# A change to a kernel

A Trainium2 kernel in raw Bass. Each change is traced through the code before it is run; then its result is given, and at the end why.

## The inputs

From the reference program:

~~~python
D_MODEL = 1024
BATCH = 1
SEQ = 1024
DEPTH = 1
DEC_BATCH = 1
DEC_SEQ = 64
PAST_LEN = 1024
CHUNK = 64
N_PAST_CHUNKS = 8
ATTN_REACH = N_PAST_CHUNKS * CHUNK
BAND = (N_PAST_CHUNKS + 1) * CHUNK
N_HEADS_A = 8
HEAD_DIM_A = 64
D_ATTN = N_HEADS_A * HEAD_DIM_A
REL_CLIP = 256
N_REL = 2 * REL_CLIP + 1
ATTN_SCALE = HEAD_DIM_A ** -0.5
N_HEADS_B = 4
DK_B = 128
DV_B = 128
D_RNN = N_HEADS_B * DK_B
IN_WIDTHS = (D_ATTN, D_ATTN, D_ATTN, D_RNN, D_RNN, D_RNN, D_RNN, D_MODEL, D_MODEL)
D_IN = sum(IN_WIDTHS)
IN_SPLITS = tuple(sum(IN_WIDTHS[:i + 1]) for i in range(len(IN_WIDTHS) - 1))
PEER_HEADS = 8
N_KEYS = 128
N_EXPERTS = N_KEYS * N_KEYS
PEER_HALF = 128
PEER_TOPK = 16
PEER_BLOCK = 128
EPS = 1e-6
kernel_name = 'streaming_hybrid_bandattn_hgrn2_peer'
_drawn_inputs = setup_inputs
def setup_inputs(seed: int = 0) -> dict:
    key = jax.random.key(seed)
    ks = jax.random.split(key, 20)
    def nrm(k, shape, scale):
        return jax.random.normal(k, shape, jnp.float32) * scale
    a_len = min(ATTN_REACH, PAST_LEN)
    return {
        'x_prompt': nrm(ks[0], (BATCH, SEQ, D_MODEL), 1.0),
        'x_sample': nrm(ks[1], (DEC_BATCH, DEC_SEQ, D_MODEL), 1.0),
        'cache_attn_k': nrm(ks[2], (DEPTH, DEC_BATCH, a_len, N_HEADS_A, HEAD_DIM_A), 1.0),
        'cache_attn_v': nrm(ks[3], (DEPTH, DEC_BATCH, a_len, N_HEADS_A, HEAD_DIM_A), 1.0),
        'state_hgrn': nrm(ks[4], (DEPTH, DEC_BATCH, N_HEADS_B, DK_B, DV_B), 0.5),
        'norm_mix': 1.0 + nrm(ks[5], (DEPTH, D_MODEL), 0.05),
        'w_in': nrm(ks[6], (DEPTH, D_MODEL, D_IN), D_MODEL ** -0.5),
        'rel_bias': nrm(ks[7], (DEPTH, N_HEADS_A, N_REL), 0.2),
        'lb_logits': nrm(ks[8], (DEPTH + 1, D_RNN), 0.1),
        'hgrn_norm': 1.0 + nrm(ks[9], (DEPTH, N_HEADS_B, DV_B), 0.05),
        'w_branch_a': nrm(ks[10], (DEPTH, D_ATTN, D_MODEL), D_ATTN ** -0.5),
        'w_branch_b': nrm(ks[11], (DEPTH, D_RNN, D_MODEL), D_RNN ** -0.5),
        'w_out': nrm(ks[12], (DEPTH, D_MODEL, D_MODEL), D_MODEL ** -0.5),
        'norm_ffn': 1.0 + nrm(ks[13], (DEPTH, D_MODEL), 0.05),
        'peer_query': nrm(ks[14], (DEPTH, D_MODEL, PEER_HEADS * 2 * PEER_HALF), D_MODEL ** -0.5),
        'peer_subkeys': nrm(ks[15], (DEPTH, 2, PEER_HEADS, N_KEYS, PEER_HALF), PEER_HALF ** -0.5),
        'peer_u': nrm(ks[16], (DEPTH, N_EXPERTS, D_MODEL), D_MODEL ** -0.5),
        'peer_v': nrm(ks[17], (DEPTH, N_EXPERTS, D_MODEL), PEER_HEADS ** -0.5),
        'norm_final': 1.0 + nrm(ks[18], (D_MODEL,), 0.05),
    }
def setup_inputs(seed=0):
    import zlib
    import numpy as np
    out = dict(_drawn_inputs(seed))
    spreads = {}
    factors = {'rel_bias': 3.104}
    for name, (base, spread) in spreads.items():
        noise = np.random.default_rng([zlib.crc32(name.encode()), seed]).standard_normal(out[name].shape)
        drawn = base * np.exp(spread * noise) if base else spread * noise
        out[name] = jnp.asarray(drawn.astype(out[name].dtype))
    for name, factor in factors.items():
        out[name] = (out[name] * factor).astype(out[name].dtype)
    return out
~~~

## The kernel

This version passes the check below. Parts that the changes do not touch are left out, as marked.

~~~python
from contextlib import ExitStack
import concourse.bass as bass
from concourse import mybir
F32 = mybir.dt.float32
U32 = mybir.dt.uint32
ALU = mybir.AluOpType
ACT = mybir.ActivationFunctionType
AX = mybir.AxisListType.X
P = 128
D = 1024
DK = D // P
SEQ = 1024
DEC = 64
CH = 64
HA = 8
DA = 512
CB = DA // P
HB = 4
EPS = 1e-6
NREL = 513
CLIP = 256
REACH = 512
WIN = 640
SCALE = 64 ** -0.5
NEG = -1e30
LOWEST = -3.0e38
NEXP = 16384
PH = 8
TOPK = 16
NL = 6
LEVELS = [32, 16, 8, 4, 2, 1]
SAMPLE = 8
GROUPS = [[(0, 128, 0)], [(1, 128, 0), (2, 128, 128)], [(3, 128, 0), (4, 128, 128)],
          [(5, 128, 0), (6, 128, 128)], [(SAMPLE, 64, 0), (7, 128, 64)]]
NG = len(GROUPS)
NT = sum(len(g) for g in GROUPS)
WG = 256
MOST = max(len(g) for g in GROUPS)
SG = [g for g in range(NG) if any(t[0] == SAMPLE for t in GROUPS[g])][0]
KV = 6
NW = 3
R = 14
ND = 6
LISTS = 4
ALL_ON_PE = "IF"
NONE_ON_PE = ""
def width(g):
    return sum(t[1] for t in GROUPS[g])
def heads_in(tid):
    return PH // 2 if tid == SAMPLE else PH
TILES = [t for g in GROUPS for t in g]
HEAD = [(tn, h) for tn, t in enumerate(TILES) for h in range(heads_in(t[0]))]
FIRST = [HEAD.index((tn, 0)) for tn in range(NT)]
HEADS = len(HEAD)
def last_head(q):
    return q + 1 == HEADS or HEAD[q + 1][1] == 0
def tiles_to(g):
    return sum(len(t) for t in GROUPS[:g])
def slices(g):
    nt = len(GROUPS[g])
    nh = sum(heads_in(t[0]) for t in GROUPS[g])
    a = [6.0, 2.5, 0.5, 1.5, 0.5, 3.0] + [2.0] * nt
    b = [1.7] * (8 + 2 * nt) + [2.0]
    c = [1.8] * (2 * (HA * nt + 3))
    d = [1.5] + [1.3] * 16 + [0.5]
    e = [1.7] * (8 + 4 * nt) + [0.5]
    f = ([2.5, 2.5, 3.0, 4.5, 2.0] + [2.3, 1.5, 1.2, 2.0] * HB + [1.0, 0.5, 2.0, 1.5]) * nt
    gg = [1.3] * 16 + [0.5]
    h = [1.7] * (4 * nt) + [0.5, 2.5, 0.5, 1.5, 3.0] + [1.5] * nt
    before = [(s, x) for s, costs in zip("ABCDEFGHI", (a, b, c, d, e, f, gg, h, [4.0])) for x in costs]
    return before + [("I", 1.5)] * (6 * nh), len(before) + 6
def units():
    out = []
    ended = {}
    for m in range(HEADS + 2):
        now = []
        for k in range(TOPK):
            now.append(("R", m, k))
            if k == 2 and 1 <= m <= HEADS:
                now.append(("G", m - 1, 0))
            if k == 9 and 1 <= m <= HEADS:
                now.append(("W", m - 1, 0))
        if m >= 2 and last_head(m - 2):
            now.append(("S", HEAD[m - 2][0], 0))
            ended[HEAD[m - 2][0]] = m
        for tn, last in ended.items():
            if m - last < 3:
                now.append(("F", tn, m - last))
        out.append(now)
    out.append([("F", NT - 1, 1), ("F", NT - 1, 2)])
    return out
def order():
    work = units()
    for stage, _ in slices(0)[0][:slices(0)[1]]:
        yield 0, stage, None
    m = 0
    for g in range(NG):
        todo = [(g, stage, c) for stage, c in slices(g)[0][slices(g)[1]:]]
        if g + 1 < NG:
            todo += [(g + 1, stage, c) for stage, c in slices(g + 1)[0][:slices(g + 1)[1]]]
        last = m + sum(heads_in(t[0]) for t in GROUPS[g])
        items = [it for now in work[m:last] for it in now]
        total = sum(c for _, _, c in todo) * (1 if g + 1 < NG else 2.5)
        spent = at = 0
        for n, it in enumerate(items):
            while at < len(todo) and spent <= total * n / len(items):
                yield todo[at][0], todo[at][1], None
                spent += todo[at][2]
                at += 1
            yield None, None, it
        for q, stage, _ in todo[at:]:
            yield q, stage, None
        m = last
    for now in work[m:]:
        for it in now:
            yield None, None, it
def split_rows():
    out = [[] for _ in range(HEADS)]
    stage = ""
    left = len(slices(NG - 1)[0])
    for g, s, it in order():
        if it is None:
            stage = s
            left -= g == NG - 1
        elif it[0] == "R" and it[1] >= 2:
            every = stage in ALL_ON_PE and left > 0
# ... lines 127 to 129 left out
ON_PE = split_rows()
# ... lines 131 to 143 left out
def weights_at():
    pe = [(q + 2, k) for q in range(HEADS) for k in ON_PE[q]]
    out = {}
    for n, (m, k) in enumerate(pe):
        out.setdefault(max(pe[max(0, n - 4)], (m - 1, 10)), []).append((m - 2, k))
    return out
def interleave(mix, unit):
    steps = {}
    for g, _, it in order():
        if it is None:
            if g not in steps:
                steps[g] = mix(g)
            next(steps[g])
        else:
            unit(*it)
    for left in steps.values():
        for _ in left:
            raise AssertionError("slices are left")
def plan_projections():
    blocks, products = [], []
    def add(g, stage, w, nk, c0, nc_, kind, what):
        b = len(blocks)
        blocks.append((w, nk, c0, nc_))
        if kind == "fm":
            for s in range(nc_ // P):
                products.append((g, stage, b, "fm", what, c0 // P + s, s, None))
        else:
            for ti in range(len(GROUPS[g])):
                products.append((g, stage, b, "tm", what, c0, 0, ti))
# ... lines 173 to 202 left out
def build(nc, x_prompt, x_sample, cache_k, cache_v, state_in, norm_mix, w_in, rel_bias, lb_logits,
# ... lines 204 to 212 left out
    for n, pr in enumerate(products):
        by_stage.setdefault((pr[0], pr[1]), []).append(n)
    att = [(g, h, ti) for g in range(NG) for h in range(HA) for ti in range(len(GROUPS[g]))]
    att_no = {s: n for n, s in enumerate(att)}
    tile_no = {(g, ti): n for n, (g, ti) in enumerate((g, ti) for g in range(NG) for ti in range(len(GROUPS[g])))}
    norm_no = {}
    for g in range(NG):
        for s in "AH":
            for ti in range(len(GROUPS[g])):
                norm_no[g, s, ti] = len(norm_no)
    norm_batch = {(g, s): 2 * g + n for g in range(NG) for n, s in enumerate("AH")}
    top_no = {}
    for g in range(NG):
        for ti in range(len(GROUPS[g])):
            for h in range(heads_in(GROUPS[g][ti][0])):
                top_no[g, ti, h] = len(top_no)
    rows_in, taken = row_table()
    diag_at = weights_at()
    made_to = [sum(len(ON_PE[p]) for p in range(q + 1)) for q in range(HEADS)]
    pe_of = [[taken["v", q, k][2] for q in range(HEADS) if HEAD[q][0] == tn for k in ON_PE[q]] for tn in range(NT)]
    h_scr = nc.dram_tensor("h_scr", (SEQ + DEC, D), F32, kind="Internal").ap()
    rel_line = nc.dram_tensor("rel_line", (HA, 768), F32, kind="Internal").ap()
    rel_scr = nc.dram_tensor("rel_scr", (HA, P, WIN), F32, kind="Internal").ap()
    sk_scr = nc.dram_tensor("sk_scr", (P, 16 * P), F32, kind="Internal").ap()
    xn_scr = nc.dram_tensor("xn_scr", (SEQ + DEC, D), F32, kind="Internal").ap()
    def rows_of(ap_prompt, ap_sample, tid):
        return ap_sample if tid == SAMPLE else ap_prompt[tid * P:(tid + 1) * P, :]
    with ExitStack() as ctx:
        def sb(name, shape, dt=F32):
            return ctx.enter_context(nc.sbuf_tensor(name, shape, dt))
        def sem(name):
            return ctx.enter_context(nc.semaphore(name))
        PS = ctx.enter_context(nc.psum_tensor("PS", [P, 8, 512], F32))
# ... lines 246 to 248 left out
        gain_mix = sb("gain_mix", [P, DK])
        lbl = sb("lbl", [P, 2, HB])
        lb = sb("lb", [P, HB])
        one_lb = sb("one_lb", [P, HB])
        iota16 = sb("iota16", [P, TOPK])
        restart = sb("restart", [P, WG])
        xnT = sb("xnT", [P, DK, WG])
        kT = sb("kT", [P, CB, KV * P])
        v = sb("v", [P, KV, DA])
        T12 = sb("T12", [P, 2, MOST, DA])
        T1 = T12[:, 0]
        T2 = T12[:, 1]
        skT = T12[:, :, :, :].rearrange("p a b c -> p (a b c)")[:, 0:2048]
        wring = sb("wring", [P, NW, 2048])
        S_tile = sb("S_tile", [P, HB, 2, P])
        S_mid = sb("S_mid", [P, HB, P])
        ss = sb("ss", [P, 8])
        rstd = sb("rstd", [P, 8])
        idx = sb("idx", [P, LISTS * P], U32)
        gates = sb("gates", [P, LISTS * P])
        arena = sb("arena", [P, 20 * WG + 7680])
        ring = sb("ring", [P, R, D])
        xt = sb("xt", [P, 2, D])
        acc = sb("acc", [P, 2, D])
        diag = sb("diag", [P, ND, P])
        hid = sb("hid", [P, 2, TOPK])
        glu = sb("glu", [P, 2, TOPK])
        wk = sb("wk", [P, 2, TOPK])
        esum = sb("esum", [P, 2])
        erstd = sb("erstd", [P, 2])
        def cut(ap, *shape):
            names = "abcd"[:len(shape)]
            if len(shape) == 1:
                return ap
            return ap.rearrange(f"p ({' '.join(names)}) -> p {' '.join(names)}", **dict(zip(names, shape)))
        def part(at, *shape):
            n = 1
            for k in shape:
                n *= k
            return cut(arena[:, 20 * WG + at:20 * WG + at + n], *shape)
        M = cut(arena[:, 0:8 * WG], DK, WG)
        Q = cut(arena[:, 8 * WG:12 * WG], CB, WG)
        K2 = cut(arena[:, 12 * WG:16 * WG], CB, WG)
        Q2 = cut(arena[:, 16 * WG:20 * WG], CB, WG)
        kC = cut(arena[:, 0:2048], CB, 4 * P)
        vC = cut(arena[:, 12 * WG:12 * WG + 2048], 4, DA)
        kS = sb("kS", [P, CB, DEC])
        vS = sb("vS", [P, DA])
        hx = part(2 * D, 2, D)
        xn = part(4 * D, 2, D)
        gain_ffn = part(6 * D, D)
        kc = part(0, 4, DA)
        bias = part(6144, 2, WIN)
        gain_hgrn = part(5120, DA)
        sc = part(0, 2, WIN)
        pt = part(2 * WIN, 2, WIN)
        nmax = part(4 * WIN, 4)
        rsum = part(4 * WIN + 4, 4)
        rinv = part(4 * WIN + 8, 4)
        sg = part(0, DK, WG)
        E = part(0, NL + 1, HB, P)
        Lq = part(3584, NL, P)
        Lk = part(4352, NL, P)
        Am = part(5120, NL + 1, P)
        attnT = part(6016, 2, P)
        ecum = part(6272, HB, P)
        kdT = part(6784, P)
        ob = part(6912, HB, P)
        ssq = part(7424, HB)
        rsq = part(7428, HB)
        elast = part(7432, HB, 2)
        junk = part(7440, P)
        qp = part(0, 2 * PH, WG)
        s1 = part(5120, 2, 2, P)
        s2 = part(5888, 2, P)
        comb = part(6144, TOPK, TOPK)
        comb2 = part(6400, TOPK * TOPK)
        eq = part(6656, 2, TOPK, TOPK)
        sv = part(7168, 2, TOPK)
        sif = part(7200, 2, TOPK)
        cv = part(7232, TOPK)
        abf = part(7248, 2, TOPK)
        i12 = part(7280, 2, TOPK)
        ge = part(7312, TOPK)
        gsum = part(7328, 1)
        ginv = part(7329, 1)
        ncv = part(7330, 1)
        si = part(7336, 2, TOPK).bitcast(U32)
        ci = part(7368, TOPK).bitcast(U32)
        ab = part(7384, 2, TOPK).bitcast(U32)
        rel = arena[0:HA, 12 * WG:12 * WG + 767]
        sk = cut(arena[:, 0:2048], 16, P)
        skTs = part(3072, 16, P)
        const_in, rel_in, sk_in, relE, rel_out, sk_tr, sk_cp, sk_out, consts, lb_d, lb_a, state_loaded = [
            sem(n) for n in ("const_in", "rel_in", "sk_in", "relE", "rel_out", "sk_tr", "sk_cp", "sk_out",
                             "consts", "lb_d", "lb_a", "state_loaded")]
        dve_chain = sem("dve_chain")
        merged = sem("merged")
        w_in_sem = [sem(f"w_landed{n}") for n in range(NW)]
        pj_ready = sem("pj_ready")
        pj_free = [sem("pj_free0"), sem("pj_free1")]
        x_in, n_sq, n_ms, n_rt, n_rs, xn_ready, tr_ready = [sem(n) for n in (
            "x_in", "n_sq", "n_ms", "n_rt", "n_rs", "xn_ready", "tr_ready")]
        tr_free = sem("tr_free")
        kc_in, vc_in, kt_tr, kt_cp, kv_out = [sem(n) for n in ("kc_in", "vc_in", "kt_tr", "kt_cp", "kv_out")]
        bias_in = [sem("bias_in0"), sem("bias_in1")]
        at_sc, at_biased, at_max, at_exp, at_pT, at_ptc, at_pv, at_rinv, at_oa = [sem(n) for n in (
            "at_sc", "at_biased", "at_max", "at_exp", "at_pT", "at_ptc", "at_pv", "at_rinv", "at_oa")]
        oT_tr, oT_cp = sem("oT_tr"), sem("oT_cp")
        f_fg, f_ln = sem("f_fg"), sem("f_ln")
        hg_D, hg_E, hg_kq, hg_L, hg_at, hg_red, hg_kdT, hg_kdc, hg_st, hg_S, hg_o, hg_oc, hg_ms, hg_rt, hg_ob, \
            hg_oT, hg_obc, st_out = [sem(n) for n in (
                "hg_D", "hg_E", "hg_kq", "hg_L", "hg_at", "hg_red", "hg_kdT", "hg_kdc", "hg_st", "hg_S", "hg_o",
                "hg_oc", "hg_ms", "hg_rt", "hg_ob", "hg_oT", "hg_obc", "st_out")]
        h_out = sem("h_out")
        skT_in, tk_sc, tk_cp, tk_done, tk_cv, tk_exp = [sem(n) for n in (
            "skT_in", "tk_sc", "tk_cp", "tk_done", "tk_cv", "tk_exp")]
        gain_in, gf_in, rel_mid, gh_in, acc_clear, folded = [sem(n) for n in (
            "gain_in", "gf_in", "rel_mid", "gh_in", "acc_clear", "folded")]
        xt_in = [sem("xt_in0"), sem("xt_in1")]
        row_in = [sem(f"row_in{r}") for r in range(R)]
        dve_used, pe_used = sem("dve_used"), sem("pe_used")
        diag_made, v_added = sem("diag_made"), sem("v_added")
        e_gelu, e_w, e_sq, e_ms, e_rt, e_y, y_out, e_rs = [sem(n) for n in (
            "e_gelu", "e_w", "e_sq", "e_ms", "e_rt", "e_y", "y_out", "e_rs")]
        block = ctx.enter_context(nc.Block())
        def n_tr(g, s, ti):
            return 2 * norm_no[g, s, ti]
        def geometry(g, ti):
            tid, rows, _ = GROUPS[g][ti]
            return rows, (REACH + DEC if tid == SAMPLE else P * (min(tid, 4) + 1))
        def gate_product(g, s, c):
            return [n for n in by_stage[g, s] if products[n][4] == "gate" and (products[n][5] - 28) % 8 == c][0]
        tile_rows = [rows for _, rows, _ in TILES]
        tile_ids = [tid for tid, _, _ in TILES]
        stn = tile_ids.index(SAMPLE)
        s_slot = (tile_ids[stn + 1] + 1) % 2
        xt_landed = [sum(48 if tile_ids[t] == SAMPLE else 32 for t in range(tn % 2, tn + 1, 2)) for tn in range(NT)]
        def list_at(q):
            tn, h = HEAD[q]
            return tn % LISTS * P + h * TOPK
        tile_at = [(g, ti) for g in range(NG) for ti in range(len(GROUPS[g]))]
        k_tiles = {g: [ti for ti, (tid, _, _) in enumerate(GROUPS[g]) if tid >= 4] for g in range(NG)}
        kt_before = {g: sum(len(k_tiles[q]) for q in range(g)) for g in range(NG + 1)}
        x_tiles = {(g, s): 16 * (2 * tiles_to(g) + (2 if s == "H" else 1) * len(GROUPS[g]))
                   for g in range(NG) for s in "AH"}
        @block.sync
        def _(sp):
            for ti, (tid, rows, _) in enumerate(GROUPS[0]):
                sp.dma_start(hx[0:rows, ti, :], rows_of(xp, xs, tid)).then_inc(x_in, 16)
            def load_weights(b):
                w, nk, c0, n = blocks[b]
                if b >= NW:
                    sp.wait_ge(pj_ready, last_product[b - NW] + 1)
                sp.dma_start(wring[:, b % NW, 0:nk * n].rearrange("p (k n) -> p k n", k=nk),
                             weights[w].rearrange("(k p) n -> p k n", p=P)[:, :, c0:c0 + n])\
                  .then_inc(w_in_sem[b % NW], 16)
            for b in range(len(blocks)):
                load_weights(b)
                if b == NW - 1:
                    sp.dma_start(sk, sub_keys[0].rearrange("a h k d -> k (a h) d")).then_inc(sk_in, 16)
            sp.wait_ge(hg_S, HB * 9)
            sp.dma_start(state_prompt[0, 0].rearrange("h k v -> k h v"), S_tile[:, :, (tile_ids[-1] + 1) % 2, :]).then_inc(st_out, 16)
            sp.wait_ge(kv_out, 32 * 5)
            sp.wait_ge(st_out, 32)
            sp.wait_ge(y_out, 16 * 9)
        @block.gpsimd
        def _(pool):
            pool.memset(ident, 0.0).then_inc(consts, 1)
            pool.wait_ge(consts, 1)
            pool.affine_select(out=ident, in_=ident, compare_op=ALU.not_equal, fill=1.0, base=0,
                               pattern=[[-1, P]], channel_multiplier=1).then_inc(consts, 1)
            pool.iota(iota16[:, :], pattern=[[1, TOPK]], base=0, channel_multiplier=0,
                      allow_small_or_imprecise_dtypes=True).then_inc(consts, 1)
            pool.memset(masks[:, 0:NL, :], 0.0).then_inc(consts, 1)
            pool.wait_ge(consts, 4)
            for lev, s in enumerate(LEVELS):
                pool.memset(masks[:, lev, :].rearrange("p (b t s) -> p b t s", t=2, s=s)[:, :, 1, :], 1.0)\
                    .then_inc(consts, 1)
            pool.wait_ge(relE, 1)
            pool.dma_start(rel_line[:, 0:767], rel[:, 0:767]).then_inc(rel_mid, 16)
            pool.wait_ge(rel_mid, 16)
            pool.dma_start(rel_scr, bass.AP(rel_line.tensor, 127, [[768, HA], [-1, P], [1, WIN]])).then_inc(rel_out, 16)
            pool.wait_ge(consts, 10)
            for lev, s in enumerate(LEVELS):
                m = masks[:, lev, :].rearrange("p (b w) -> p b w", w=2 * s)
                nb = P // (2 * s)
                pool.affine_select(out=m, in_=m, compare_op=ALU.is_ge, fill=0.0, base=0,
                                   pattern=[[-2 * s, nb], [0, 2 * s]], channel_multiplier=1).then_inc(consts, 1)
            pool.wait_ge(consts, 16)
            for lev, s in enumerate(LEVELS):
                m = masks[:, lev, :].rearrange("p (b w) -> p b w", w=2 * s)
                nb = P // (2 * s)
                pool.affine_select(out=m, in_=m, compare_op=ALU.is_ge, fill=0.0, base=s - 1,
                                   pattern=[[2 * s, nb], [0, 2 * s]], channel_multiplier=-1).then_inc(consts, 1)
            def load_tile(tn):
                g, ti = tile_at[tn]
                tid, rows, _ = GROUPS[g][ti]
                pool.wait_ge(h_out, 32 * tiles_to(g + 1))
                if tn >= 2:
                    pool.wait_ge(y_out, 16 * (tn - 1))
                pool.dma_start(xt[0:rows, tn % 2, :], xn_scr[tid * P:tid * P + rows, :]).then_inc(xt_in[tn % 2], 16)
                if tid == SAMPLE:
                    pool.dma_start(xt[DEC:P, tn % 2, :], xn_scr[tid * P:tid * P + rows, :]).then_inc(xt_in[tn % 2], 16)
                    pool.memset(acc[DEC:P, tn % 2, :], 0.0).then_inc(acc_clear, 1)
                pool.dma_start(acc[0:rows, tn % 2, :], h_scr[tid * P:tid * P + rows, :]).then_inc(xt_in[tn % 2], 16)
            for n, (m, kind, q, k) in enumerate(rows_in):
                tn, h = HEAD[q]
                g, ti = tile_at[tn]
                if kind == "u" and k == 0:
                    if h == 0:
                        load_tile(tn)
                    pool.wait_ge(tk_done, top_no[g, ti, h] + 1)
                if n >= R:
                    _, who, seq = taken[rows_in[n - R][1:]]
                    pool.wait_ge(dve_used if who == "dve" else pe_used, seq + 1)
                at = list_at(q) + k
                pool.indirect_dma_start(
                    ring[:, n % R, :], None, u_tab if kind == "u" else v_tab,
                    bass.IndirectOffsetOnAxis(ap=idx[:, at:at + 1], axis=0)).then_inc(row_in[n % R], 16)
        @block.tensor
        def _(pe):
            def product(n, act_in):
                g, _, b, kind, what, _, s, ti = products[n]
                _, nk, _, ncol = blocks[b]
                w = wring[:, b % NW, 0:nk * ncol].rearrange("p (k n) -> p k n", k=nk)
                pe.wait_ge(w_in_sem[b % NW], 16 * (b // NW + 1))
                if n >= 2:
                    pe.wait_ge(pj_free[n % 2], n // 2)
                for k in range(nk):
                    if kind == "fm":
                        W = width(g)
                        mm = pe.matmul(PS[:, n % 2, 0:W], w[:, k, s * P:(s + 1) * P], act_in[:, k, 0:W],
                                       start=(k == 0), stop=(k == nk - 1))
                    else:
                        _, rows, c0 = GROUPS[g][ti]
                        mm = pe.matmul(PS[0:rows, n % 2, 0:ncol], act_in[:, k, c0:c0 + rows], w[:, k, :],
                                       start=(k == 0), stop=(k == nk - 1))
                mm.then_inc(pj_ready, 1)
            def turn_rows(g, s, ti):
                tid, rows, c0 = GROUPS[g][ti]
                pe.wait_ge(xn_ready, norm_no[g, s, ti] + 1)
                for half in range(2):
                    m = n_tr(g, s, ti) + half
                    if m >= 4:
                        pe.wait_ge(tr_free, m - 3)
                    for k in range(4):
                        kk = 4 * half + k
                        mm = pe.transpose(PS[:, m % 4, k * P:k * P + rows], xn[0:rows, ti, kk * P:(kk + 1) * P],
                                          ident[0:rows, 0:rows])
                    mm.then_inc(tr_ready, 1)
            pe.wait_ge(consts, 2)
            def mix(g):
                tiles = GROUPS[g]
                nt = len(tiles)
                W = width(g)
                for _ in range(6):
                    yield
                for ti in range(nt):
                    turn_rows(g, "A", ti)
                    yield
                pe.wait_ge(tr_free, n_tr(g, "A", nt - 1) + 2)
                for i, n in enumerate(by_stage[g, "B"]):
                    product(n, xnT)
                    yield
                for n in by_stage[g, "B"][-2:]:
                    pe.wait_ge(pj_free[n % 2], n // 2 + 1)
                kt = kt_before[g]
                turns = [(kS if tiles[ti][0] == SAMPLE else kT[:, :, tiles[ti][0] % KV * P:(tiles[ti][0] % KV + 1) * P],
                          tiles[ti][1]) for ti in k_tiles[g]]
                for i, (src, rows) in enumerate(turns):
                    for c in range(CB):
                        mm = pe.transpose(PS[0:rows, 2 + i, c * P:(c + 1) * P], src[:, c, 0:rows], ident[:, :])
                    mm.then_inc(kt_tr, 1)
                if g == SG:
                    pe.wait_ge(kc_in, 16)
                    for t in range(4):
                        i = len(turns) + t
                        if i >= 4:
                            pe.wait_ge(kt_cp, kt + i - 3)
                        for c in range(CB):
                            mm = pe.transpose(PS[:, 2 + i % 4, c * P:(c + 1) * P], kc[:, t, c * P:(c + 1) * P],
                                              ident[:, :])
                        mm.then_inc(kt_tr, 1)
                if g == 0:
                    pe.wait_ge(sk_in, 16)
                    for b in range(4):
                        for k in range(4):
                            mm = pe.transpose(PS[:, 2 + b, k * P:(k + 1) * P], sk[:, 4 * b + k, :], ident[:, :])
                        mm.then_inc(sk_tr, 1)
                yield
                if k_tiles[g]:
                    pe.wait_ge(kt_cp, kt + len(k_tiles[g]) + (4 if g == SG else 0))
                if g == 0:
                    pe.wait_ge(sk_cp, 4)
                if g == SG:
                    pe.wait_ge(vc_in, 16)
                steps = [s for s in att if s[0] == g]
                def keys_of(ti):
                    tid, rows, _ = tiles[ti]
                    if tid == SAMPLE:
                        return [(kC[:, :, t * P:(t + 1) * P], vC[:, t, :], P) for t in range(4)] + [
                            (kS, vS, DEC)]
                    return [(kT[:, :, t % KV * P:(t % KV + 1) * P], v[:, t % KV, :], P)
                            for t in range(max(0, tid - 4), tid + 1)]
                def scores(step):
                    i = att_no[step]
                    _, h, ti = step
                    tid, rows, c0 = tiles[ti]
                    if i >= 2:
                        pe.wait_ge(at_ptc, i - 1)
                    p0 = 64 * (h % 2)
                    q = Q[p0:p0 + 64, h // 2, c0:c0 + rows]
                    bank = 2 + 2 * (i % 2)
                    for n, (kk, _, nk) in enumerate(keys_of(ti)):
                        mm = pe.matmul(PS[0:rows, bank + n // 4, (n % 4) * P:(n % 4) * P + nk], q,
                                       kk[p0:p0 + 64, h // 2, 0:nk], start=True, stop=True)
                    mm.then_inc(at_sc, 1)
                def turn_weights(step):
                    i = att_no[step]
                    _, h, ti = step
                    tid, rows, c0 = tiles[ti]
                    bank = 2 + 2 * (i % 2)
                    pe.wait_ge(at_exp, i + 1)
                    for n, (_, _, nk) in enumerate(keys_of(ti)):
                        mm = pe.transpose(PS[0:nk, bank + n // 4, (n % 4) * P:(n % 4) * P + rows],
                                          sc[0:rows, i % 2, n * P:n * P + nk], ident[0:rows, 0:rows])
                    mm.then_inc(at_pT, 1)
                def values(step):
                    i = att_no[step]
                    _, h, ti = step
                    tid, rows, c0 = tiles[ti]
                    pe.wait_ge(at_ptc, i + 1)
                    if i >= 2:
                        pe.wait_ge(at_oa, i - 1)
                    kv = keys_of(ti)
                    for n, (_, vv, nk) in enumerate(kv):
                        mm = pe.matmul(PS[0:rows, i % 2, 0:64], pt[0:nk, i % 2, n * P:n * P + rows],
                                       vv[0:nk, h * 64:(h + 1) * 64], start=(n == 0), stop=(n == len(kv) - 1))
                    mm.then_inc(at_pv, 1)
                n = len(steps)
                for k in range(n + 3):
                    if k < n:
                        scores(steps[k])
                    yield
                    if 1 <= k <= n:
                        turn_weights(steps[k - 1])
                    if 2 <= k <= n + 1:
                        values(steps[k - 2])
                    yield
                pe.wait_ge(at_oa, att_no[steps[-1]] + 1)
                for ti, (tid, rows, c0) in enumerate(tiles):
                    for c in range(CB):
                        mm = pe.transpose(PS[:, 2 + ti, c * P:c * P + rows], T1[0:rows, ti, c * P:(c + 1) * P],
                                          ident[0:rows, 0:rows])
                    mm.then_inc(oT_tr, 1)
                yield
                pe.wait_ge(oT_cp, tile_no[g, nt - 1] + 1)
                for i, n in enumerate(by_stage[g, "D"]):
                    product(n, Q if products[n][4] == "branch" else xnT)
                    yield
                yield
                for i, n in enumerate(by_stage[g, "E"]):
                    product(n, xnT)
                    yield
                yield
                for ti, (tid, rows, c0) in enumerate(tiles):
                    ft = tile_no[g, ti]
                    nch = rows // CH
                    for _ in range(4):
                        yield
                    if tid == SAMPLE:
                        pe.wait_ge(state_loaded, 16)
                    yield
                    def turn_keys(h):
                        fh = ft * HB + h
                        if fh >= 1:
                            pe.wait_ge(hg_S, fh)
                        if h == 0:
                            pe.wait_ge(hg_kq, ft + 1)
                            if ft >= 1:
                                pe.wait_ge(hg_obc, ft)
                        pe.transpose(PS[0:rows, 5, 0:P], E[:, NL, h, 0:rows], ident[:, :]).then_inc(hg_kdT, 1)
                    def outputs(h):
# ... lines 633 to 637 left out
                        pe.matmul(PS[0:rows, 4, 0:P], attnT[0:rows, fh % 2, 0:rows], T1[0:rows, ti, h * P:(h + 1) * P],
                                  start=True, stop=True, skip_group_check=True)
                        s_in = S_tile[:, h, s_slot if tid == SAMPLE else tid % 2, :]
                        for c in range(nch):
                            mm = pe.matmul(PS[c * CH:(c + 1) * CH, 4, 0:P], ecum[:, h, c * CH:(c + 1) * CH],
# ... lines 643 to 700 left out
                def key_scores(i):
# ... lines 702 to 707 left out
                    if o >= 2:
                        pe.wait_ge(tk_cp, o - 1)
                    for r0, hh in ((0, h), (DEC, h + PH // 2)) if tid == SAMPLE else ((0, h),):
                        for p in range(2):
                            mm = pe.matmul(PS[r0:r0 + rows, 2 + o % 2, p * P:(p + 1) * P], qp[:, 2 * hh + p, c0:c0 + rows],
                                           skT[:, (p * PH + hh) * P:(p * PH + hh + 1) * P], start=True, stop=True)
                    mm.then_inc(tk_sc, 1)
                def head_of(i):
                    for n in qn[each * i + 2:each * (i + 1) + 2]:
                        product(n, xnT)
                    key_scores(i)
# ... lines 719 to 727 left out
            def unit(kind, m, k):
                if kind == "S" and m == stn:
                    pe.wait_ge(dve_used, 1 + max(taken["v", q, k_][2] for q in range(FIRST[m], FIRST[m] + heads_in(SAMPLE))
                                                 for k_ in range(TOPK) if k_ not in ON_PE[q]))
                    for half in range(2):
# ... lines 733 to 745 left out
                for half in range(2):
                    mm = pe.matmul(PS[0:rows, 6 + half, :], diag[:, seq % ND, 0:rows],
                                   ring[:, n % R, 512 * half:512 * (half + 1)],
                                   start=(seq == pe_of[tn][0]), stop=(seq == pe_of[tn][-1] and tn != stn),
                                   skip_group_check=True)
# ... lines 751 to 753 left out
        def _(act):
            with nc.allow_non_contiguous_dma(reason="small vectors laid over partitions"):
                act.dma_start(gain_mix[:, :], norm_mix[0].rearrange("(k p) -> p k", p=P)).then_inc(const_in, 16)
                act.dma_start(lbl[:, :, :], lb_logits.rearrange("a (h p) -> p a h", p=P)).then_inc(const_in, 16)
                act.dma_start(rel[:, 383:767], bass.AP(rel_bias.tensor, NREL - 1, [[NREL, HA], [-1, 384]]))\
                   .then_inc(rel_in, 16)
            act.wait_ge(consts, 2)
            act.wait_ge(lb_d, 1)
            act.activation(lb[:, :], lbl[:, 0, :], ACT.Sigmoid).then_inc(lb_a, 1)
            def load_x(g):
                for ti, (tid, rows, _) in enumerate(GROUPS[g]):
                    act.dma_start(hx[0:rows, ti, :], rows_of(xp, xs, tid)).then_inc(x_in, 16)
            def load_bias(g, h):
                bh = g * HA + h
                if bh >= 2:
                    q = att_no[((bh - 2) // HA, (bh - 2) % HA, len(GROUPS[(bh - 2) // HA]) - 1)]
                    act.wait_ge(at_biased, q + 1)
                for t0, j0 in ((0, 0), (64, 64)):
                    act.dma_start(bias[t0:t0 + 64, bh % 2, j0:j0 + 576], rel_scr[h, t0:t0 + 64, j0:j0 + 576])\
                       .then_inc(bias_in[bh % 2], 16)
            def norm_squares(g):
                for ti, (tid, rows, c0) in enumerate(GROUPS[g]):
                    act.activation(xn[0:rows, ti, :], hx[0:rows, ti, :], ACT.Square,
                                   accum_out=ss[0:rows, ti:ti + 1]).then_inc(n_sq, 1)
            def norm_root(g, s):
                act.wait_ge(n_ms, norm_batch[g, s] + 1)
                act.activation(rstd[:, 0:len(GROUPS[g])], ss[:, 0:len(GROUPS[g])], ACT.Sqrt).then_inc(n_rt, 1)
            def sigmoid_gates(g, s, W):
                for i, n in enumerate(by_stage[g, s]):
                    if products[n][4] == "gate":
                        act.wait_ge(pj_ready, n + 1)
                        act.activation(sg[:, (products[n][5] - 28) % 8, 0:W], PS[:, n % 2, 0:W], ACT.Sigmoid)\
                           .then_inc(pj_free[n % 2], 1)
                    yield
                yield
            def mix(g):
                tiles = GROUPS[g]
                nt = len(tiles)
                W = width(g)
                yield
                if g > 0:
                    act.wait_ge(tk_done, top_no[g, 0, 0])
                    load_bias(g, 0)
                    load_bias(g, 1)
                if g == SG:
                    act.dma_start(kc, cache_k[0, 0].rearrange("(t p) h d -> p t (h d)", p=P)).then_inc(kc_in, 16)
                    act.dma_start(vC, cache_v[0, 0].rearrange("(t p) h d -> p t (h d)", p=P)).then_inc(vc_in, 16)
# ... lines 801 to 826 left out
                for i_, n in enumerate(by_stage[g, "B"]):
# ... lines 828 to 831 left out
                    elif what == "k":
                        c -= 4
                        for tid, rows, c0 in tiles:
                            t0 = tid % KV * P
                            dst = kS[:, c, 0:DEC] if tid == SAMPLE else kT[:, c, t0:t0 + P]
                            i = act.activation(dst, PS[:, n % 2, c0:c0 + rows], ACT.Copy)
                    else:
                        tid, rows, _ = tiles[ti]
                        dst = vS if tid == SAMPLE else v[:, tid % KV, :]
                        i = act.activation(dst[0:rows, c - 1024:c - 768], PS[0:rows, n % 2, 0:256], ACT.Copy)
                    i.then_inc(pj_free[n % 2], 1)
                    yield
                kt = kt_before[g]
                for i_, ti in enumerate(k_tiles[g]):
                    tid, rows, _ = tiles[ti]
                    act.wait_ge(kt_tr, kt + i_ + 1)
                    act.activation(T2[0:rows, ti, :], PS[0:rows, 2 + i_, :], ACT.Copy).then_inc(kt_cp, 1)
                if g == SG:
                    for t in range(4):
                        i_ = len(k_tiles[g]) + t
                        act.wait_ge(kt_tr, kt + i_ + 1)
                        act.activation(kC[:, :, t * P:(t + 1) * P],
                                       PS[:, 2 + i_ % 4, :].rearrange("p (c t) -> p c t", c=CB), ACT.Copy)\
                           .then_inc(kt_cp, 1)
                if k_tiles[g]:
                    act.wait_ge(kt_cp, kt + len(k_tiles[g]))
                for ti in k_tiles[g]:
                    tid, rows, _ = tiles[ti]
                    ko = k_sample[0, 0] if tid == SAMPLE else k_prompt[0, 0, (tid - 4) * P:(tid - 3) * P]
                    vo = v_sample[0, 0] if tid == SAMPLE else v_prompt[0, 0, (tid - 4) * P:(tid - 3) * P]
                    act.dma_start(ko.rearrange("t h d -> t (h d)"), T2[0:rows, ti, :]).then_inc(kv_out, 16)
                    vt = vS[0:rows, :] if tid == SAMPLE else v[:, tid % KV, :]
                    act.dma_start(vo.rearrange("t h d -> t (h d)"), vt).then_inc(kv_out, 16)
                act.dma_start(gain_hgrn, bass.AP(hgrn_norm.tensor, 0, [[0, P], [1, DA]])).then_inc(gh_in, 16)
# ... lines 866 to 876 left out
                def exps(step):
                    i = att_no[step]
                    _, h, ti = step
                    rows, w = geometry(g, ti)
                    act.wait_ge(at_max, i + 1)
                    act.activation(sc[0:rows, i % 2, 0:w], sc[0:rows, i % 2, 0:w], ACT.Exp,
                                   bias=nmax[0:rows, i % 4:i % 4 + 1],
                                   accum_out=rsum[0:rows, i % 4:i % 4 + 1]).then_inc(at_exp, 1)
# ... lines 885 to 900 left out
                def scaled(step):
                    i = att_no[step]
                    _, h, ti = step
                    rows = tiles[ti][1]
                    act.wait_ge(at_rinv, i + 1)
                    act.wait_ge(at_pv, i + 1)
                    act.activation(T1[0:rows, ti, h * 64:(h + 1) * 64], PS[0:rows, i % 2, 0:64], ACT.Copy,
                                   scale=rinv[0:rows, i % 4:i % 4 + 1]).then_inc(at_oa, 1)
                steps = [s for s in att if s[0] == g]
                n = len(steps)
                for k in range(n + 3):
                    if 1 <= k <= n:
                        exps(steps[k - 1])
                        _, h, ti = steps[k - 1]
                        if ti == nt - 1 and h + 2 < HA:
                            load_bias(g, h + 2)
                    yield
# ... lines 918 to 929 left out
                if g == 0:
                    act.wait_ge(sk_out, 16)
                if any(k_tiles[q] for q in range(g + 1)):
                    act.wait_ge(kv_out, 32 * sum(len(k_tiles[q]) for q in range(g + 1)))
                for i_, n in enumerate(by_stage[g, "E"]):
                    _, _, b, kind, what, c, s, ti = products[n]
# ... lines 936 to 952 left out
                for ti, (tid, rows, c0) in enumerate(tiles):
# ... lines 954 to 963 left out
                    def keys_turned(h):
                        fh = ft * HB + h
                        act.wait_ge(hg_kdT, fh + 1)
                        if fh >= 1:
                            act.wait_ge(hg_st, fh)
                        act.activation(kdT[0:rows, :], PS[0:rows, 5, 0:P], ACT.Copy).then_inc(hg_kdc, 1)
                    def outputs(h):
                        fh = ft * HB + h
                        act.wait_ge(hg_o, fh + 1)
                        if h == 0 and ft >= 1:
                            act.wait_ge(hg_oT, ft)
                        act.activation(ob[0:rows, h, :], PS[0:rows, 4, 0:P], ACT.Copy)
                        if fh >= 1:
                            act.wait_ge(hg_oc, fh)
                        act.activation(junk[0:rows, :], PS[0:rows, 4, 0:P], ACT.Square,
                                       accum_out=ssq[0:rows, h:h + 1]).then_inc(hg_oc, 1)
# ... lines 980 to 987 left out
                    outputs(HB - 1)
                    if tid == SAMPLE:
                        act.wait_ge(hg_S, HB * (stn + 1))
                        act.dma_start(state_sample[0, 0].rearrange("h k v -> k h v"), S_mid[:, :, :]).then_inc(st_out, 16)
# ... lines 992 to 1048 left out
                for i in range(len(turns)):
                    if i + 1 < len(turns):
                        copy_scores(i + 1)
                        if i + 2 == len(turns) and g + 1 < NG:
                            load_x(g + 1)
                    o = top_no[g, turns[i][0], turns[i][1]]
# ... lines 1055 to 1061 left out
            def make_diag(q, k):
                rows = tile_rows[HEAD[q][0]]
                seq = taken["v", q, k][2]
                if k == ON_PE[q][0]:
                    act.wait_ge(e_w, q + 1)
                if seq >= ND:
                    act.wait_ge(pe_used, seq - ND + 1)
                act.activation(diag[:, seq % ND, 0:rows], sel[:, :] if rows == DEC else ident, ACT.Copy,
                               scale=wk[:, q % 2, k:k + 1]).then_inc(diag_made, 1)
# ... lines 1071 to 1094 left out
        def _(dve):
            chain = [0]
            def link(ins):
                chain[0] += 1
                ins.then_inc(dve_chain, 1)
                dve.wait_ge(dve_chain, chain[0])
# ... lines 1101 to 1113 left out
            def norm_mean(g, s):
                nt = len(GROUPS[g])
                dve.wait_ge(n_sq, norm_no[g, s, nt - 1] + 1)
                dve.tensor_scalar(ss[:, 0:nt], ss[:, 0:nt], 1.0 / D, EPS, ALU.mult, ALU.add).then_inc(n_ms, 1)
# ... lines 1118 to 1140 left out
            def mix(g):
                tiles = GROUPS[g]
                W = width(g)
# ... lines 1144 to 1157 left out
                if g == 0:
                    dve.wait_ge(rel_in, 16)
                    dve.tensor_copy(rel[:, 0:383], rel[:, 383:384].to_broadcast([HA, 383])).then_inc(relE, 1)
                for _ in range(8 + 2 * nt):
                    yield
                yield
                def bias_max(step):
                    i = att_no[step]
                    _, h, ti = step
                    rows, w = geometry(g, ti)
                    bh = g * HA + h
                    dve.wait_ge(at_sc, i + 1)
                    dve.wait_ge(bias_in[bh % 2], 32 * (bh // 2 + 1))
# ... lines 1171 to 1183 left out
                def inverse_sum(step):
                    i = att_no[step]
                    _, h, ti = step
                    rows, w = geometry(g, ti)
                    dve.wait_ge(at_exp, i + 1)
                    if i >= 4:
                        dve.wait_ge(at_oa, i - 3)
                    dve.reciprocal(rinv[0:rows, i % 4:i % 4 + 1], rsum[0:rows, i % 4:i % 4 + 1]).then_inc(at_rinv, 1)
                steps = [s for s in att if s[0] == g]
                n = len(steps)
                for k in range(n + 3):
# ... lines 1195 to 1199 left out
                    yield
                if g == SG:
                    dve.wait_ge(kv_out, 32 * sum(len(k_tiles[q]) for q in range(g + 1)))
                yield
                yield from gated(g, "D", W)
# ... lines 1205 to 1227 left out
                if g == 0:
                    dve.wait_ge(consts, 22)
                if g == SG:
                    dve.wait_ge(state_loaded, 16)
                for ti, (tid, rows, c0) in enumerate(tiles):
# ... lines 1233 to 1258 left out
                    for h in range(HB):
# ... lines 1260 to 1283 left out
                        if ft == stn + 1:
                            dve.wait_ge(st_out, 16)
                        s_in = S_tile[:, h, s_slot if tid == SAMPLE else tid % 2, :]
                        i = dve.scalar_tensor_tensor(out=S_mid[:, h, :], in0=s_in, scalar=elast[:, h, 0:1],
                                                     in1=PS[:, 5, P:2 * P], op0=ALU.mult, op1=ALU.add)
# ... lines 1289 to 1309 left out
                def add_out(n):
                    _, _, b, kind, what, c, s, ti = products[n]
                    rows = tiles[ti][1]
                    dve.wait_ge(pj_ready, n + 1)
                    dve.tensor_tensor(hx[0:rows, ti, c:c + 256], PS[0:rows, n % 2, 0:256], hx[0:rows, ti, c:c + 256],
                                      ALU.add).then_inc(pj_free[n % 2], 1)
# ... lines 1316 to 1390 left out
            def unit(kind, m, k):
# ... lines 1392 to 1397 left out
                elif kind == "R":
                    if m < HEADS:
# ... lines 1400 to 1406 left out
                        dve.wait_ge(row_in[n % R], 16 * (n // R + 1))
                        row = ring[:, n % R, :]
                        dve.tensor_tensor_reduce(row, row, xt[:, s, :], 1.0, 0.0, ALU.mult, ALU.add,
                                                 hid[:, m % 2, k:k + 1]).then_inc(dve_used, 1)
                    if m >= 2 and k not in ON_PE[m - 2]:
# ... lines 1412 to 1418 left out
                        dve.wait_ge(dve_used, latest[0])
                        dve.scalar_tensor_tensor(out=acc[:, s, :], in0=ring[:, n % R, :],
                                                 scalar=wk[:, q % 2, k:k + 1], in1=acc[:, s, :],
                                                 op0=ALU.mult, op1=ALU.add).then_inc(dve_used, 1)
# ... lines 1423 to 1448 left out
_INS = ["x_prompt", "x_sample", "cache_attn_k", "cache_attn_v", "state_hgrn", "norm_mix", "w_in", "rel_bias",
        "lb_logits", "hgrn_norm", "w_branch_a", "w_branch_b", "w_out", "norm_ffn", "peer_query", "peer_subkeys",
        "peer_u", "peer_v", "norm_final"]
_FLAT = {"peer_u": 1, "peer_v": 1}
_OUTS = [(1, SEQ, D), (1, DEC, D), (1, 1, 512, HA, 64), (1, 1, 512, HA, 64), (1, 1, HB, P, P),
         (1, 1, DEC, HA, 64), (1, 1, DEC, HA, 64), (1, 1, HB, P, P)]
def kernel(**inputs):
    import numpy as _np
# ... lines 1457 to 1461 left out
    for name in _INS:
# ... lines 1463 to 1466 left out
        args.append(nc.dram_tensor(f"in_{name}", a.shape, _mybir.dt.from_np(a.dtype), kind="ExternalInput").ap())
    for i, shape in enumerate(_OUTS):
        args.append(nc.dram_tensor(f"out_{i}", shape, _mybir.dt.float32, kind="ExternalOutput").ap())
# ... lines 1470 to 1474 left out
~~~

## The check

Each version is built for the chip and then run in the instruction-level simulator with its race detector on. The run must end, and the outputs must be finite and agree with the reference within bounds. A version can fail by a data race, a semaphore race, a deadlock, NaN or inf, wrong values, a read of memory that it has not written, or a refusal by the build. The simulator fills memory that was never written with NaN and refuses most reads of bytes that still belong to an earlier tile.

## Change 1, to the kernel above

~~~diff
--- before.py
+++ after.py
@@ -30,8 +30,8 @@
 NL = 6
 LEVELS = [32, 16, 8, 4, 2, 1]
 SAMPLE = 8
-GROUPS = [[(0, 128, 0)], [(1, 128, 0), (2, 128, 128)], [(3, 128, 0), (4, 128, 128)],
-          [(5, 128, 0), (6, 128, 128)], [(SAMPLE, 64, 0), (7, 128, 64)]]
+GROUPS = [[(SAMPLE, 64, 0), (0, 128, 64)], [(1, 128, 0), (2, 128, 128)], [(3, 128, 0), (4, 128, 128)],
+          [(5, 128, 0), (6, 128, 128)], [(7, 128, 0)]]
 NG = len(GROUPS)
 NT = sum(len(g) for g in GROUPS)
 WG = 256
@@ -336,8 +336,8 @@
         si = part(7336, 2, TOPK).bitcast(U32)
         ci = part(7368, TOPK).bitcast(U32)
         ab = part(7384, 2, TOPK).bitcast(U32)
-        rel = arena[0:HA, 12 * WG:12 * WG + 767]
-        sk = cut(arena[:, 0:2048], 16, P)
+        rel = ring[0:HA, 2, 0:767]
+        sk = cut(ring[:, 0:2, :].rearrange("p a b -> p (a b)"), 16, P)
         skTs = part(3072, 16, P)
         const_in, rel_in, sk_in, relE, rel_out, sk_tr, sk_cp, sk_out, consts, lb_d, lb_a, state_loaded = [
             sem(n) for n in ("const_in", "rel_in", "sk_in", "relE", "rel_out", "sk_tr", "sk_cp", "sk_out",
@@ -531,6 +531,7 @@
                                               ident[:, :])
                         mm.then_inc(kt_tr, 1)
                 if g == 0:
+                    pe.wait_ge(kt_cp, len(k_tiles[g]) + 4)
                     pe.wait_ge(sk_in, 16)
                     for b in range(4):
                         for k in range(4):
~~~

### Trace

1. The hunks in order.
 - `GROUPS`: the sample tile (id 8, 64 rows) moves from group 4 to group 0, beside tile 0 at column 64. Group 4 is now tile 7 alone. This moves `SG`, `stn`, `s_slot`, the tile order, and everything indexed by tile position.
 - `rel` moves from `arena` to `ring` slot 2, and `sk` from `arena` columns 0:2048 to `ring` slots 0 and 1.
 - PE gains `pe.wait_ge(kt_cp, len(k_tiles[g]) + 4)` before the `sk` transposes into banks 2 to 5.

2. Derived numbers. `SG` = 0, `NT` = 9, `HEADS` = 4 + 8·8 = 68, `stn` = 0. `s_slot = (tile_ids[stn + 1] + 1) % 2` = 1. Tile 0 reads state slot 0 and leaves its result in slot 1. The prompt store reads slot (7+1)%2 = 0, which is where tile 7 writes. The sample reads slot 1 before tile 0 replaces it. `hg_S` still totals 36, and the sample store waits for 4. The zeroing and the state load are left out.

3. Does the new wait block? `k_tiles[0]` = [0], because id 8 >= 4. Turn 0 uses bank 2. The cache turns i = 1..4 use banks 3, 4, 5, 2, and i = 4 waits for `kt_cp` >= 1. ACT increments `kt_cp` once for the sample and four times for `kC`, giving 5. The added wait asks for 1 + 4 = 5, and every transpose those copies need is issued earlier on PE. It completes, and banks 2 to 5 are drained before `sk` reuses them.

4. Can a gather overwrite `sk` or `rel` too early? `ring` has 14 slots of 1024 floats. Slots 0 and 1 hold exactly 2048, and 767 fits slot 2. Pool issues `rel_line` from `rel`, then executes `pool.wait_ge(rel_mid, 16)` before its gathers. Its first gather also waits for `tk_done` >= 1. That follows PE's key scores, which come after the `sk` transposes and the `sk_cp` wait. These reads are closed by that chain.

5. Does the move clear the new cache users? `kC` takes arena 0:2048 and `vC` 3072:5120, the two former homes of `sk` and `rel`. `kc` is part 0:2048, `hx` 2048:4096 and `skTs` 3072:5120. `hx` tile 1 now overlaps `skTs`, but the attention scratch `pt` (1280:2560) already consumes `hx` and `x_tiles` counts a second load for "H". The placement of that load is left out, so no fault is shown.

6. Counts. `xt_landed[0]` = 48 matches three DMAs for the sample; position 2 expects 80. `load_tile(0)` waits for `h_out` >= 64, for two tiles. `kv_out` needs 32 at group 0 and ends at 160, for ids 8, 4, 5, 6, 7. At `ft == 1` DVE waits `st_out` >= 16, supplied by the sample store. They agree.

7. What full-height operations meet a 64-row tile first? `norm_squares(0)` writes `accum_out=ss[0:rows, ti:ti + 1]`. For `ti` = 0 `rows` = 64, so `ss[0:64, 0]` is written; for `ti` = 1 `ss[0:128, 1]` is written. Then `norm_mean` runs `dve.tensor_scalar(ss[:, 0:nt], ss[:, 0:nt], ...)` with `nt` = 2, on 128 partitions and both columns. Who wrote `ss[64:128, 0]`? Before the change, group 0's tile 0 had 128 rows, so column 0 was full from the start, and the sample in group 4 merely met old finite values. Now the sample is the first user of column 0, and no printed line writes those 64 values.

8. Could anything else initialise them? `ss` is its own `sb` tensor, not an arena view. Pool's printed memsets touch `ident`, `masks` and `acc`. The diff adds no memset. The DVE prologue (lines 1101 to 1113) is left out, so an unseen clear cannot be excluded. The wait on `n_sq` >= 2 orders the two squares, but supplies no value for partitions 64 to 127.

9. Where would it go? ACT's `norm_root` takes Sqrt of `ss[:, 0:2]` into `rstd[:, 0:2]`, again full height. Row-limited consumers would keep the outputs clean, but the read itself is of never-written bytes and comes in stage A of group 0, ahead of projections. Attention's `rsum`, `nmax` and `sc` are used as `[0:rows]`, so they are unaffected. Middle group 2 has two full tiles and last group 4 uses column 0 at 128 rows.

10. Weighing: the moved buffers, the bank reuse and the tile counts close. The remaining fault is the full-height read of `ss` in `norm_mean(0, "A")`, met on every schedule unless an unseen line clears it. The forecast is a stop on a read of unwritten memory, with NaN as its visible value.

Verdict before the run: it reads memory that it has not written, or goes out of bounds (chance of passing: 27 in 100).

### Result

The version failed with a data race.

~~~text
RaceCondition: Single-core race (core 0)
READ(T12) without proper synchronization with prior op WRITE(T12) which is Activation instruction #759, but this READ is only synchronized with Activation instructions through #755. The current op is SDMA packets on HWDGE queue of Activation (qActDynamicHW) engines 0,1,2,3,4,5,6,7,8,9,10,11,12,13,14,15 (#72 on engine 0).
Prior Instruction I-20369 : ACT Activation wait:S[kt_tr]>=2 out=[dt.float32@T12_set+1536:[[2048, 128], [1, 512]]] in=[dt.float32@PS_set+1024:[[4096, 128], [1, 512]], 0, 1, 0] func=ActivationFunctionType.Copy  update:S[kt_cp]++1
Current Instruction I-20371 : ACT DMACopy wait:S[kt_cp]>=2 out=[dt.float32@out_2_set:[[512, 128], [1, 512]]] in=[dt.float32@T12_set+1536:[[2048, 128], [1, 512]]] queue=qActDynamicHW mode=Copy oob_is_err=True cce_op=AluOpType.bypass single_packet=False ant_dge_precooked=True  update:S[kv_out]+=16
~~~

## Why change 1 failed

Another version passed the same check. Against the failing version:

~~~diff
--- before.py
+++ after.py
@@ -389,7 +389,7 @@
             return tn % LISTS * P + h * TOPK
         tile_at = [(g, ti) for g in range(NG) for ti in range(len(GROUPS[g]))]
         k_tiles = {g: [ti for ti, (tid, _, _) in enumerate(GROUPS[g]) if tid >= 4] for g in range(NG)}
-        kt_before = {g: sum(len(k_tiles[q]) for q in range(g)) for g in range(NG + 1)}
+        kt_before = {g: sum(len(k_tiles[q]) for q in range(g)) + (4 if g > SG else 0) for g in range(NG + 1)}
         x_tiles = {(g, s): 16 * (2 * tiles_to(g) + (2 if s == "H" else 1) * len(GROUPS[g]))
                    for g in range(NG) for s in "AH"}
         @block.sync
~~~

The rule is in the code: ACT's wait targets come from `kt_before`, while `kt_cp` and `kt_tr` are also incremented by the four cache turns of group `SG`. In the failing version `kt_before` sums only `len(k_tiles[q])`.

With `SG` = 0, group 0 adds 1 + 4 = 5 to each semaphore, but `kt_before[2]` is 1. Group 2 has `k_tiles` = [1] (tile 4). ACT waits `kt_tr` >= 2, copies bank 2 into `T2[0:rows, 1, :]`, then waits `kt_cp` >= 2 before the k output DMA. T2 for tile 1 begins at 1024 + 512 = 1536, the offset printed. Both waits were already met at 5, so nothing makes the DMA wait for I-20369.

The repair adds 4 for every `g > SG`. The targets become 6, a value that only this group's turn and copy reach. That cures the order. It also mends the PE waits on `kt_cp` and the ACT waits on `kt_tr`, both equally early here.

A chip would be exposed too. The Trainium skill's PSUM page says the sequencer waits only for earlier instructions to be dispatched, not completed. The DMA can therefore read old T2 bytes into `out_2`. Not run on a chip.

The trace in hindsight. Steps 3 and 6 missed it. Step 3 counted five `kt_cp` increments in group 0, but never carried the 5 to later groups. Step 6 wrote "They agree" after counting `kv_out` and `st_out`, without evaluating `kt_before`. The printed `kt_before = {g: sum(len(k_tiles[q]) for q in range(g)) ...}` gives 1 for group 2. The semaphore already stood at 5, but `act.wait_ge(kt_cp, kt + len(k_tiles[g]))` asks for 2. In the original order `SG` was the last group, so no later group used the shortened base.

Steps 7 to 10 ranked the full-height read of `ss` as met on every schedule. The run reached group 2 without stopping on it, and the passing version has the same `norm_mean` and `accum_out=ss[0:rows, ti:ti + 1]` lines. It was therefore no stopping fault in this check. Step 8 had itself noted that a clear could not be excluded, yet step 10 let it decide. Step 9 visited group 2 only for its two full tiles.

To carry over. When work that adds extra semaphore increments moves from the last group to an earlier one, recompute the cumulative base of that semaphore for every later group, and check that each wait cannot already be met by the moved increments.
